# A change to a kernel

A Trainium2 kernel in Tile. Each change is traced through the code before it is run; then its result is given, and at the end why.

## The inputs

From the reference program:

~~~python
D_MODEL = 1024
BATCH = 1
SEQ = 512
DEPTH = 4
N_MIXERS = 3
GRID_W = 64
D_FF = -(-8 * D_MODEL // (3 * 256)) * 256
NORM_EPS = 1e-6
NEG_INF = -1e30
QBLK = 128
A_GROUPS = ((128, 1), (512, 4), (2048, 16))
A_NG = len(A_GROUPS)
A_HEAD_DIM = 64
A_HEADS = D_MODEL // A_HEAD_DIM
A_QKV = 3 * A_NG * A_HEADS * A_HEAD_DIM
B_HEAD_DIM = 128
B_HEADS = D_MODEL // B_HEAD_DIM
B_KV_HEADS = 2
B_ROPE_THETA = 10000.0
B_QKV = (B_HEADS + 2 * B_KV_HEADS) * B_HEAD_DIM
C_HEADS = 16
C_Q_LORA = 384
C_KV_LORA = 256
C_NOPE = 64
C_ROPE = 32
C_V = 64
C_ROPE_THETA = 10000.0
C_IN = C_Q_LORA + C_KV_LORA + C_ROPE
N_A = (DEPTH + 2) // 3
N_B = (DEPTH + 1) // 3
N_C = DEPTH // 3
kernel_name = 'hybrid_dilated_axial_mla_encoder'
_drawn_inputs = setup_inputs
def setup_inputs(seed: int = 0) -> dict:
    key = jax.random.key(seed)
    ks = jax.random.split(key, 20)
    f32 = jnp.float32
    def w(k, shape, fan_in):
        return jax.random.normal(k, shape, f32) * (fan_in ** -0.5)
    def g(k, shape):
        return 1.0 + 0.05 * jax.random.normal(k, shape, f32)
    return {
        'x': jax.random.normal(ks[0], (BATCH, SEQ, D_MODEL), f32),
        'norm_mix_pre': g(ks[1], (DEPTH, D_MODEL)),
        'norm_mix_post': g(ks[2], (DEPTH, D_MODEL)),
        'norm_ffn_pre': g(ks[3], (DEPTH, D_MODEL)),
        'norm_ffn_post': g(ks[4], (DEPTH, D_MODEL)),
        'ffn_wg': w(ks[5], (DEPTH, D_MODEL, D_FF), D_MODEL),
        'ffn_wu': w(ks[6], (DEPTH, D_MODEL, D_FF), D_MODEL),
        'ffn_wd': w(ks[7], (DEPTH, D_FF, D_MODEL), D_FF),
        'a_wqkv': w(ks[8], (N_A, D_MODEL, A_QKV), D_MODEL),
        'a_wo': w(ks[9], (N_A, A_HEADS * A_HEAD_DIM, D_MODEL), A_HEADS * A_HEAD_DIM),
        'b_wqkv': w(ks[10], (N_B, D_MODEL, B_QKV), D_MODEL),
        'b_qnorm': g(ks[11], (N_B, B_HEAD_DIM)),
        'b_knorm': g(ks[12], (N_B, B_HEAD_DIM)),
        'b_wo': w(ks[13], (N_B, B_HEADS * B_HEAD_DIM, D_MODEL), B_HEADS * B_HEAD_DIM),
        'c_win': w(ks[14], (N_C, D_MODEL, C_IN), D_MODEL),
        'c_qnorm': g(ks[15], (N_C, C_Q_LORA)),
        'c_kvnorm': g(ks[16], (N_C, C_KV_LORA)),
        'c_wuq': w(ks[17], (N_C, C_Q_LORA, C_HEADS * (C_NOPE + C_ROPE)), C_Q_LORA),
        'c_wukv': w(ks[18], (N_C, C_KV_LORA, C_HEADS * (C_NOPE + C_V)), C_KV_LORA),
        'c_wo': w(ks[19], (N_C, C_HEADS * C_V, D_MODEL), C_HEADS * C_V),
    }
def setup_inputs(seed=0):
    import zlib
    import numpy as np
    out = dict(_drawn_inputs(seed))
    spreads = {}
    factors = {'b_knorm': 2.848, 'c_qnorm': 8.0}
    for name, (base, spread) in spreads.items():
        noise = np.random.default_rng([zlib.crc32(name.encode()), seed]).standard_normal(out[name].shape)
        drawn = base * np.exp(spread * noise) if base else spread * noise
        out[name] = __import__('jax').numpy.asarray(drawn.astype(out[name].dtype))
    for name, factor in factors.items():
        out[name] = (out[name] * factor).astype(out[name].dtype)
    return out
~~~

## The kernel

This version passes the check below. Parts that the changes do not touch are left out, as marked.

~~~python
import math
from contextlib import ExitStack
import numpy as np
import concourse.bass as bass
import concourse.tile as tile
from concourse import mybir
from concourse.masks import make_identity
F32 = mybir.dt.float32
F32R = mybir.dt.float32r
AF = mybir.ActivationFunctionType
ALU = mybir.AluOpType
AX = mybir.AxisListType
P = 128
S = 512
D = 1024
NB = S // P
KD = D // P
# ... lines 18 to 25 left out
def _slope(g, h):
    n = A_NG * A_HEADS
    return float(np.float32(2.0 ** (-8.0 * (g * A_HEADS + h + 1) / n)))
def const_tables():
# ... lines 30 to 38 left out
    dist = np.concatenate([t0, t1, t2], axis=1)
# ... lines 40 to 43 left out
    t = np.arange(S)
    cs, sn = [], []
    for pos in (t // 64, t % 64):
        a = angles(pos, 64)
        c, s = np.cos(a), np.sin(a)
        cs += [c, c]
        sn += [-s, s]
    bcos = np.concatenate(cs, axis=1).astype(f)
# ... lines 52 to 56 left out
    sc = f(96.0 ** -0.5)
    cq = np.empty((P, S), f)
    cq[:64] = -sc
    cq[64:96] = -(ccos.T * sc)
    cq[96:] = -(csin.T * sc)
    return {
        "t_dist": dist,
# ... lines 64 to 68 left out
class Filler:
    def __init__(self, gen, done):
        self.gen, self.done, self.credit = gen, done, 0.0
    def step(self):
        c = next(self.gen, None)
        if c is None or c == "wait":
            self.credit = 0.0
            return False
        self.credit -= c
        return True
    def run(self, us):
        self.credit += us
        while self.credit > 0 and self.step():
            pass
    def until(self, key):
        while key not in self.done and self.step():
            pass
class Net:
    def __init__(self, ctx, tc, a):
        self.tc, self.nc, self.a = tc, tc.nc, a
# ... lines 89 to 95 stand in the diff
        self.ident = self.base.tile([P, P], F32, name="ident")
        make_identity(nc, self.ident)
        self.mhalf = self.base.tile([P, 8], F32, name="mhalf")
        nc.vector.memset(self.mhalf, -0.5)
        self.h = [self.base.tile([P, D], F32, name=f"h{t}") for t in range(NB)]
        self.yh = self.base.tile([P, KD, S + 64], F32R, name="yh")
        self.yl = self.base.tile([P, KD, S + 64], F32R, name="yl")
        self.n = 0
    def uid(self, s):
        self.n += 1
        return f"{s}_{self.n}"
    def bank(self, tag):
        return self.ps.tile([P, 512], F32, tag=tag, name=self.uid("ps" + tag))
    def split(self, hi, lo, src, eng=None):
        nc = self.nc
        nc.scalar.activation(hi, src, AF.Copy)
        (eng or nc.vector).tensor_tensor(lo, src, hi.bitcast(F32), op=ALU.subtract)
    def wtiles(self):
        raw = self.wp.tile([P, 1024], F32, tag="raw", name=self.uid("raw"), bufs=3)
        hi = self.wp.tile([P, 1024], F32R, tag="whi", name=self.uid("whi"))
        lo = self.wp.tile([P, 1024], F32R, tag="wlo", name=self.uid("wlo"))
        return raw, hi, lo
    def wload(self, src, shape):
        n = int(np.prod(shape))
        raw, hi, lo = self.wtiles()
        names = "abc"[: len(shape)]
        view = lambda x: x[:, :n].rearrange(
            f"p ({' '.join(names)}) -> p {' '.join(names)}", **dict(zip(names, shape)))
        self.nc.sync.dma_start(out=view(raw), in_=src)
        for c in (slice(0, n // 2), slice(n // 2, n)):
            self.split(hi[:, c], lo[:, c], raw[:, c])
        return view(hi), view(lo)
    def mm3(self, out, sh, sl, mh, ml, start, stop):
        nc = self.nc
        nc.tensor.matmul(out, sh, mh, start=start, stop=False)
        nc.tensor.matmul(out, sh, ml, start=False, stop=False)
        nc.tensor.matmul(out, sl, mh, start=False, stop=stop)
    def gain(self, row, pool, tag):
        g = pool.tile([P, D], F32, tag=tag, name=self.uid("gain"), bufs=1)
        self.nc.gpsimd.dma_start(out=g, in_=row.partition_broadcast(P))
        return g
    def rstd(self, ss, n, count):
        nc = self.nc
        v = self.small.tile([P, 8], F32, tag="var", name=self.uid("var"))
        nc.vector.tensor_scalar(v[:, :n], ss, 1.0 / count, EPS, op0=ALU.mult, op1=ALU.add)
        r = self.small.tile([P, 8], F32, tag="rstd", name=self.uid("rstd"))
        nc.gpsimd.tensor_tensor(r[:, :n], v[:, :n], self.mhalf[:, :n], op=ALU.pow)
        return r
    def pre_norm(self, t, gain):
# ... lines 145 to 148 left out
        for c in hv:
            ss.append(self.small.tile([P, 1], F32, tag="ss", name=self.uid("ss")))
# ... lines 151 to 153 left out
        v = self.small.tile([P, 1], F32, tag="v0", name=self.uid("v0"))
# ... lines 155 to 166 left out
    def norm_t(self, t, yn, wrap):
        for i, tag in enumerate(("p", "o")):
# ... lines 169 to 172 left out
            src = pt.rearrange("p (k t) -> p k t", k=4)
            ks = slice(4 * i, 4 * i + 4)
# ... lines 175 to 180 left out
        for _ in range(min(n, len(self.pending))):
            self.pending.pop(0)()
    def rows_out(self, yp, stat, nf, w, acc_in, final, late=None, R=3):
        nc = self.nc
        npair = nf // 2
        v0 = {}
# ... lines 187 to 194 left out
        def evac(t, half, bank):
# ... lines 196 to 205 left out
            src = bank
            if acc_in:
                nc.vector.tensor_tensor(y, bank, y, op=ALU.add)
                src = y
# ... lines 210 to 222 left out
        def one(bank, f, t, wt):
            sh, sl = stat(f)
            tb = slice(t * P, (t + 1) * P)
# ... lines 226 to 229 left out
        ws, banks = {}, {}
        if late is None:
            banks = {t: self.bank("aass"[t]) for t in range(NB)}
            for pr in range(npair):
                wt = load(0, pr)
# ... lines 235 to 255 left out
        banks = {t: self.bank("popo"[t]) for t in range(NB)}
        cut = npair - R if final is not None else npair
        for pr in range(cut):
            wt = load(1, pr)
# ... lines 260 to 281 left out
    def ffn(self, i, final):
        nc, tc = self.nc, self.tc
        wg, wu, wd = self.a["ffn_wg"][i], self.a["ffn_wu"][i], self.a["ffn_wd"][i]
        with ExitStack() as es:
            hp = es.enter_context(tc.tile_pool(name=self.uid("hp"), bufs=13, reuse_waits="tile"))
            yp = es.enter_context(tc.tile_pool(name=self.uid("yp"), bufs=1, reuse_waits="tile"))
            hT = {}
            def gate_up(fp):
                wt = {}
                def load(m):
                    w = (wg, wu)[m]
                    wt[m] = [self.wload(w[kk * 512:(kk + 1) * 512, fp * 256:(fp + 1) * 256]
                                        .rearrange("(k p) f -> p k f", p=P), (4, 256)) for kk in range(2)]
                def mm(m, j, ms):
                    for k in range(KD):
                        wh, wl = wt[m][k // 4]
                        self.mm3(bk[m][j][:, ms], wh[:, k % 4, j * P:(j + 1) * P], wl[:, k % 4, j * P:(j + 1) * P],
                                 self.yh[:, k, ms], self.yl[:, k, ms], k == 0, k == KD - 1)
                bk = [[self.bank(t) for t in ("a", "s")], [self.bank(t) for t in ("p", "o")]]
                if fp == 0:
                    self.flush(len(self.pending) - 2)
                    load(0)
                    mm(0, 0, slice(0, 256))
                    mm(0, 1, slice(0, 256))
                    self.flush(1)
                    load(1)
                    mm(1, 0, slice(0, 256))
                    self.flush(1)
                    mm(1, 1, slice(0, 256))
                    for m in range(2):
                        for j in range(2):
                            mm(m, j, slice(256, 512))
                else:
                    for m in range(2):
                        load(m)
                        for j in range(2):
                            mm(m, j, slice(0, 512))
                for j in range(2):
                    f = 2 * fp + j
                    sg = yp.tile([P, 512], F32, tag="sg", name=self.uid("sg"), bufs=2)
                    nc.scalar.activation(sg, bk[0][j], AF.Silu)
                    nc.vector.tensor_tensor(sg, sg, bk[1][j], op=ALU.mult)
                    ht = hp.tile([P, 2, 512], F32R, tag="hT", name=self.uid("hT"))
                    self.split(ht[:, 0, :], ht[:, 1, :], sg)
                    hT[f] = ht
            c1 = 12
            stat = lambda c: lambda f: (hT[c + f][:, 0, :], hT[c + f][:, 1, :])
            for fp in range(c1 // 2):
                gate_up(fp)
            acc = [yp.tile([P, D], F32, tag=f"y{t}", name=self.uid("y")) for t in range(NB)]
            for _ in self.rows_out(yp, stat(0), c1, wd[:c1 * P, :], acc, None):
                pass
            for fp in range(c1 // 2, NF // 2):
                gate_up(fp)
            for _ in self.rows_out(yp, stat(c1), NF - c1, wd[c1 * P:, :], acc, final):
                pass
    def mixer_a(self, j, final):
# ... lines 339 to 465 stand in the diff
            for i in range(2):
# ... lines 467 to 544 stand in the diff
            banks[g, s] = self.bank("aass"[n])
            for k in range(KD):
                qk_mm(banks[g, s], wts[g, s], slice(0, 256), k)
            self.flush(1)
# ... lines 549 to 604 stand in the diff
        nc = self.nc
        units = [(h, b) for h in heads for b in range(NB)]
        pr, ob, pt = {}, {}, {}
        def scores(h, b):
            q, k, v, vc, dst = get(h)
            qs = slice(b * P, (b + 1) * P)
            sp = self.bank("s")
            self.mm3(sp, q[0][:, qs], q[1][:, qs], k[0], k[1], True, True)
            m = self.small.tile([P, 1], F32, tag="m", name=self.uid("m"))
            nc.vector.tensor_reduce(m, sp, axis=AX.X, op=ALU.min)
            x = ap.tile([P, S], F32, tag="pr", name=self.uid("pr"), bufs=4 if G == 1 else 3)
            l = self.small.tile([P, 1], F32, tag="l", name=self.uid("l"))
            nc.scalar.activation(x, sp, AF.Exp, bias=m, scale=-1.0, accum_out=l)
            r = self.small.tile([P, 1], F32, tag="r", name=self.uid("r"))
            nc.vector.reciprocal(r, l)
            nc.gpsimd.tensor_scalar(x, x, r, 1.0, op0=ALU.mult, op1=ALU.mult)
            pr[h, b] = x
        def transposes(h, b):
            x = pr.pop((h, b))
            tp = self.bank("p")
            for c in range(NB):
                nc.tensor.transpose(tp[:, c * P:(c + 1) * P], x[:, c * P:(c + 1) * P], self.ident)
            i = b % G
            if i == 0:
                pt[h, b // G] = [ap.tile([P, NB, G * P], F32R, tag=f"pt{n}", name=self.uid("pt"), bufs=4 if G == 1 else 3)
                                 for n in range(2)]
            t = pt[h, b // G]
            qs = slice(i * P, (i + 1) * P)
            self.split(t[0][:, :, qs], t[1][:, :, qs], tp.rearrange("p (c q) -> p c q", c=NB))
        def values(h, b):
            if b % G != G - 1:
                return
            q, k, v, vc, dst = get(h)
            t = pt.pop((h, b // G))
            if b == G - 1:
                ob[h] = self.bank("o")
            qs = slice((b // G) * G * P, (b + 1) * P)
            for c in range(NB):
                self.mm3(ob[h][:M, qs], v[0][:, c, vc], v[1][:, c, vc], t[0][:, c, :], t[1][:, c, :],
                         c == 0, c == NB - 1)
            if b == NB - 1:
                self.split(dst[0], dst[1], ob.pop(h)[:M, :])
                self.odone.add(h)
        for n in range(len(units) + lv):
            if n < len(units):
                before(*units[n])
# ... lines 651 to 657 left out
    def mixer_tail(self, eo, es, w, final, ready, before_last=None, src=None):
        holder = {}
        def late():
            if before_last:
                before_last()
            es.close()
            holder["yp"] = eo.enter_context(self.tc.tile_pool(name=self.uid("yp"), bufs=1, reuse_waits="tile"))
        class YP:
            def tile(self, *a, **k):
                return holder["yp"].tile(*a, **k)
        def stat(f):
            assert ready(f), f
            return src(f) if src else (self.yh[:, f, :S], self.yl[:, f, :S])
        return Filler(self.rows_out(YP(), stat, KD, w, None, final, late), set())
    def mixer_b(self, j, final):
        nc, tc = self.nc, self.tc
        w = self.a["b_wqkv"][j]
        yh, yl = self.yh, self.yl
        eo = ExitStack()
        qo = eo.enter_context(tc.tile_pool(name=self.uid("bqo"), bufs=1, reuse_waits="tile"))
        qT = [qo.tile([P, 8, S], F32R, name=self.uid("qT")) for _ in range(2)]
        es = eo.enter_context(ExitStack())
        qp = es.enter_context(tc.tile_pool(name=self.uid("bqk"), bufs=1, reuse_waits="tile"))
        ap = es.enter_context(tc.tile_pool(name=self.uid("bpr"), bufs=2, reuse_waits="tile"))
# ... lines 682 to 685 left out
        for nm, src in (("c", "t_bcos"), ("s", "t_bsin")):
# ... lines 687 to 690 left out
        kpool = kp.enter_context(tc.tile_pool(name=self.uid("bk"), bufs=1, reuse_waits="tile"))
        for who, src, sc in (("k", "b_knorm", 1.0), ("q", "b_qnorm", -(P ** -0.5))):
# ... lines 693 to 704 left out
        def rope(bk, n, t, who, dst, d0):
# ... lines 706 to 711 left out
            xn = ap.tile([P, 4, P], F32, tag="xn", name=self.uid("xn"))[:, :n, :]
            nc.vector.tensor_tensor(xn, x, r[:, :n].unsqueeze(2).to_broadcast([P, n, P]), op=ALU.mult)
            xs = ap.tile([P, 4, P], F32, tag="xs", name=self.uid("xs"), bufs=1)[:, :n, :]
            x5 = xn.rearrange("p h (a s f) -> p h a s f", a=2, s=2)
            o5 = xs.rearrange("p h (a s f) -> p h a s f", a=2, s=2)
            st = tabs[who, "s"][:, t, :].rearrange("p (a s f) -> p a s f", a=2, s=2)
# ... lines 718 to 724 left out
            def tr():
                tp = self.bank("p")
# ... lines 727 to 732 left out
        done = set()
        def chunk(ci):
            c0 = (1024, 0, 512)[ci]
            wt = [self.wload(w[kk * 256:(kk + 1) * 256, c0:c0 + 512].rearrange("(k p) f -> p k f", p=P),
                             (2, 512)) for kk in range(4)]
            trs = []
            for t in range(NB):
                bk = self.bank("a")
                tb = slice(t * P, (t + 1) * P)
                for k in range(KD):
                    wh, wl = wt[k // 2]
# ... lines 744 to 765 left out
        ap2 = es.enter_context(tc.tile_pool(name=self.uid("bat"), bufs=2, reuse_waits="tile"))
        q0 = Filler(chunk(1), done)
# ... lines 768 to 770 left out
        self.odone = set()
# ... lines 772 to 775 left out
        wo = self.mixer_tail(eo, es, self.a["b_wo"][j], final, lambda f: f in self.odone,
                             src=lambda f: (qT[0][:, f, :], qT[1][:, f, :]))
# ... lines 778 to 788 left out
    def mixer_c(self, j, final):
# ... lines 790 to 792 left out
        yh, yl = self.yh, self.yl
        eo = ExitStack()
        es = eo.enter_context(ExitStack())
        cp = es.enter_context(tc.tile_pool(name=self.uid("cc"), bufs=1, reuse_waits="tile"))
        ap = es.enter_context(tc.tile_pool(name=self.uid("ca"), bufs=2, reuse_waits="tile"))
# ... lines 798 to 804 left out
        for k0, nm, n in ((0, "c_qnorm", 384), (3, "c_kvnorm", 256)):
# ... lines 806 to 818 left out
                xs = ap.tile([P, 32], F32, tag="xs", name=self.uid("xs"))
# ... lines 820 to 836 left out
        def chunk(ci):
            c0, n, kk = ((384, 288, 3), (0, 384, 2))[ci]
            wt = {}
# ... lines 840 to 843 left out
            for t in range(NB):
                bk = self.bank("a")
                tb = slice(t * P, (t + 1) * P)
                for k in range(KD):
                    wh, wl = wt[k - k % kk]
# ... lines 849 to 860 left out
        for _ in range(2):
            next(g)
            self.flush(1)
        for _ in g:
# ... lines 865 to 872 left out
        for _ in g:
# ... lines 874 to 876 left out
        done = set()
        def proj_kv(p):
            if p % 2 == 0:
                u = p // 2
                raw, hi, lo = self.wtiles()
                rv = raw.rearrange("p (k h c e) -> p k c h e", k=2, h=4, c=2)
# ... lines 883 to 892 left out
                for tp_ in range(2):
                    bk = self.bank("a")
                    for i in range(2):
                        t = 2 * tp_ + i
                        tb = slice(t * P, (t + 1) * P)
# ... lines 898 to 901 left out
                    src = bk.rearrange("p (c x e) -> p x c e", c=2, x=2)
# ... lines 903 to 916 left out
        def proj_q(p):
            raw, hi, lo = self.wtiles()
            rv = raw[:, :576].rearrange("p (k h e) -> p k h e", k=3, h=2)
# ... lines 920 to 937 left out
        for _ in proj_kv(0):
            pass
        rest.pop(0)()
        for _ in proj_q(0):
            pass
        def filler():
            for p in range(1, 8):
                while self.cstep < 8 * (p - 1):
                    yield "wait"
                yield from proj_kv(p)
                yield from proj_q(p)
        fill = Filler(filler(), done)
        self.cstep = 0
        fill.run(1.0)
        self.odone = set()
        def get(h):
            p, hh = divmod(h, 2)
            rows = slice(hh * 64, hh * 64 + 64)
            return (qT[h], kT[(p % 2) * 2 + hh], vq[p], rows, (yh[rows, p, :S], yl[rows, p, :S]))
        wo = self.mixer_tail(eo, es, a["c_wo"][j], final, lambda f: 2 * f + 1 in self.odone)
        def before(h, b):
            if b == 0:
                fill.until(h)
        def each(n, half):
            self.cstep = n + 1
            if n < 56:
                fill.run(0.42)
            elif n < 64:
                if n == 56:
                    fill.run(1e9)
                wo.run(0.5)
        self.dense(ap, range(C_HEADS), get, 64, 1, before, each)
        wo.run(1e9)
        eo.close()
    def run(self, stages):
        nc, a = self.nc, self.a
        self.dram = None
        for t in range(NB):
            nc.sync.dma_start(out=self.h[t], in_=a["x"][t * P:(t + 1) * P, :])
        def pre(st):
            kind, j, i = st
            return a["norm_ffn_pre" if kind == "F" else "norm_mix_pre"][i]
        def post(st):
            kind, j, i = st
            return a["norm_ffn_post" if kind == "F" else "norm_mix_post"][i]
        wrap = stages[0][0] == "A"
        self.pending = []
        with self.tc.tile_pool(name="gp", bufs=1, reuse_waits="tile") as gp:
            g = self.gain(pre(stages[0]), gp, "gpre")
            for t in range(NB):
                self.pending.append(lambda t=t, yn=self.pre_norm(t, g): self.norm_t(t, yn, wrap))
        for n, st in enumerate(stages):
            nxt = stages[n + 1] if n + 1 < len(stages) else None
            final = (post(st), pre(nxt) if nxt else None, bool(nxt) and nxt[0] == "A")
            kind, j, i = st
            run = {"F": self.ffn, "A": self.mixer_a, "B": self.mixer_b, "C": self.mixer_c}[kind]
            with ExitStack() as es:
                if kind in MANUAL:
                    es.enter_context(self.tc.manual_schedule(engines={mybir.EngineType.PE}))
                run(i if kind == "F" else j, final)
MANUAL = "AF"
STAGES = [("A", 0, 0), ("F", 0, 0), ("B", 0, 1), ("F", 0, 1), ("C", 0, 2), ("F", 0, 2), ("A", 1, 3), ("F", 0, 3)]
def net_kernel(tc, a, stages=STAGES):
# ... lines 1001 to 1007 stand in the diff
        "c_wukv", "c_wo"]
def kernel(**inputs):
    import concourse.bacc as bacc
    from concourse.bass_utils import run_bass_kernel_spmd
    nc = bacc.Bacc("TRN2", target_bir_lowering=False, num_devices=1)
    arrays = {n: np.ascontiguousarray(inputs[n]) for n in _INS}
    arrays["x"] = arrays["x"].reshape(S, D)
    arrays.update(const_tables())
    aps = {}
    for n, v in arrays.items():
        aps[n] = nc.dram_tensor(n, v.shape, mybir.dt.from_np(v.dtype), kind="ExternalInput").ap()
    aps["out"] = nc.dram_tensor("out", (S, D), F32, kind="ExternalOutput").ap()
    with tile.TileContext(nc, schedule_with_timeline_sim=True) as tc:
        net_kernel(tc, aps)
    r = run_bass_kernel_spmd(nc, [arrays], core_ids=[0])
    return r.results[0]["out"].reshape(1, S, D)
~~~

## The check

Each version is built for the chip and then run in the instruction-level simulator with its race detector on. The run must end, and the outputs must be finite and agree with the reference within bounds. A version can fail by a data race, a semaphore race, a deadlock, NaN or inf, wrong values, a read of memory that it has not written, or a refusal by the build. The simulator fills memory that was never written with NaN and refuses most reads of bytes that still belong to an earlier tile. Tile gives a tile its slot at its first write; tiles of one tag take their slots in the order in which the code first writes them, while other ready work may be reordered; a deadlock over slots is found when the kernel is built.

## Change 1, to the kernel above

~~~diff
--- before.py
+++ after.py
@@ -89,7 +89,7 @@
         nc = self.nc
         pool = lambda name, bufs, **k: ctx.enter_context(tc.tile_pool(name=name, bufs=bufs, **k))
         self.base = pool("base", 1)
-        self.wp = pool("wp", 5)
+        self.wp = pool("wp", 4)
         self.work = pool("work", 2)
         self.small = pool("small", 5)
         self.ps = pool("ps", 2, space=bass.MemoryType.PSUM)
@@ -339,127 +339,179 @@
         nc, tc = self.nc, self.tc
         w = self.a["a_wqkv"][j]
         yh, yl = self.yh, self.yl
-        scr = self.scr
         eo = ExitStack()
-        op = eo.enter_context(tc.tile_pool(name=self.uid("aot"), bufs=8, reuse_waits="tile"))
+        op = eo.enter_context(tc.tile_pool(name=self.uid("aot"), bufs=7, reuse_waits="tile"))
         es = eo.enter_context(ExitStack())
-        ap = es.enter_context(tc.tile_pool(name=self.uid("aat"), bufs=2, reuse_waits="tile"))
-        dist = ap.tile([P, 512], F32, tag="dist", name=self.uid("dist"), bufs=1)
+        ap = es.enter_context(tc.tile_pool(name=self.uid("aat"), bufs=1, reuse_waits="tile"))
+        dist = ap.tile([P, 512], F32, name=self.uid("dist"))
         nc.gpsimd.dma_start(out=dist, in_=self.a["t_dist"])
-        vt, qk, oT = {}, {}, {}
+        kd = [[ap.tile([P, NB, 2, P], F32R, name=self.uid("kd")) for _ in range(2)] for _ in range(2)]
+        for hh in range(2):
+            for x in kd[hh]:
+                for g in range(2):
+                    nc.gpsimd.memset(x[g * 64:g * 64 + 64, :, 1 - g, :].bitcast(F32), 0.0)
+        st, oT = {}, {}
         done = set()
-        def proj_v(u):
-            tiles = []
-            for _ in range(2):
-                v0 = ap.tile([P, NB, P], F32, tag="v0", name=self.uid("v0"), bufs=3)
-                v12 = ap.tile([P, 4, 2, P], F32, tag="v12", name=self.uid("v12"), bufs=3)
-                tiles.append((v0, v12))
-            for g in range(3):
-                c0 = 2 * 3072 + g * 1024 + u * 256
-                wt = [self.wload(w[kk * 512:(kk + 1) * 512, c0:c0 + 256]
-                                 .rearrange("(k p) f -> p k f", p=P), (4, 256)) for kk in range(2)]
-                for cp in range(2):
-                    bk = self.bank("a")
-                    for ci in range(2):
-                        c = 2 * cp + ci
-                        tb = slice(64 + c * P, 192 + c * P) if g == 0 else slice(c, S, 4)
-                        for k in range(KD):
-                            wh, wl = wt[k // 4]
-                            self.mm3(bk[:, ci * 256:(ci + 1) * 256], yh[:, k, tb], yl[:, k, tb],
-                                     wh[:, k % 4, :], wl[:, k % 4, :], k == 0, k == KD - 1)
-                            if k % 2:
-                                yield 0.65
-                    src = bk.rearrange("p (c x e) -> p x c e", c=2, x=2)
-                    for x in range(2):
-                        v0, v12 = tiles[x]
-                        dst = v0[:, 2 * cp:2 * cp + 2, :] if g == 0 else v12[:, 2 * cp:2 * cp + 2, g - 1, :]
-                        nc.scalar.activation(dst, src[:, x], AF.Copy)
-            vt[2 * u], vt[2 * u + 1] = tiles
-            done.add(("v", u))
+        self.odone = set()
+        self.unit = -1
+        new = lambda tag, shape, dt=F32R, bufs=1: ap.tile(shape, dt, tag=tag, name=self.uid(tag), bufs=bufs)
+        def wait(n):
+            while self.unit < n:
+                yield "wait"
+        def vproj(wt, tiles, tok):
+            for cp in range(2):
+                bk = self.bank("a")
+                for ci in range(2):
+                    tb = tok(2 * cp + ci)
+                    for k in range(KD):
+                        wh, wl = wt[k // 4]
+                        self.mm3(bk[:, ci * 256:(ci + 1) * 256], yh[:, k, tb], yl[:, k, tb],
+                                 wh[:, k % 4, :], wl[:, k % 4, :], k == 0, k == KD - 1)
+                        if k % 2:
+                            yield 0.65
+                t = tiles(cp)
+                cs = slice(2 * cp, 2 * cp + 2)
+                self.split(t[0][:, cs, :], t[1][:, cs, :], bk.rearrange("p (c e) -> p c e", c=2))
+        def proj_v0(u):
+            c0 = 2 * 3072 + u * 256
+            wt = [self.wload(w[kk * 512:(kk + 1) * 512, c0:c0 + 256]
+                             .rearrange("(k p) f -> p k f", p=P), (4, 256)) for kk in range(2)]
+            def tiles(cp):
+                if cp == 0:
+                    st["v0"] = [new(f"v0{i}", [P, NB, 256]) for i in range(2)]
+                return st["v0"]
+            g = vproj(wt, tiles, lambda c: slice(64 + c * P, 192 + c * P))
+            yield from gated(g, 8, 16 * u - 2)
+            done.add(("v0", u))
+        def proj_v12(p):
+            c0 = 2 * 3072 + 1024
+            wt = []
+            for kk in range(2):
+                raw, hi, lo = self.wtiles()
+                rv = raw.rearrange("p (k g c) -> p k g c", k=4, g=2)
+                for g in range(2):
+                    cg = c0 + g * 1024 + p * P
+                    nc.sync.dma_start(out=rv[:, :, g, :], in_=w[kk * 512:(kk + 1) * 512, cg:cg + P]
+                                      .rearrange("(k p) c -> p k c", p=P))
+                for c in (slice(0, 512), slice(512, 1024)):
+                    self.split(hi[:, c], lo[:, c], raw[:, c])
+                wt.append([x.rearrange("p (k f) -> p k f", k=4) for x in (hi, lo)])
+            def tiles(cp):
+                if cp == 0:
+                    st["v12"] = [new(f"v12{i}", [P, NB, 256]) for i in range(2)]
+                return st["v12"]
+            g = vproj(wt, tiles, lambda c: slice(c, S, 4))
+            yield from gated(g, 8, 8 * p + 2)
+            done.add(("v12", p))
+        def gated(gen, n, unit):
+            for i, c in enumerate(gen):
+                yield c
+                if i == n - 1:
+                    yield from wait(unit)
         def qk_load(g, s, p):
             c0 = s * 3072 + g * 1024 + p * P
             return self.wload(w[:, c0:c0 + P].rearrange("(k p) f -> p k f", p=P), (8, P))
         def qk_mm(bk, wt, ms, k):
             self.mm3(bk[:, ms], wt[0][:, k, :], wt[1][:, k, :], yh[:, k, ms], yl[:, k, ms], k == 0, k == KD - 1)
-        def qk_tiles(p):
-            q0 = ap.tile([P, S], F32, tag="q0", name=self.uid("q0"))
-            k0 = ap.tile([P, S], F32, tag="k0", name=self.uid("k0"))
-            q12 = ap.tile([P, 2, S], F32, tag="q12", name=self.uid("q12"))
-            k12 = ap.tile([P, 2, S], F32, tag="k12", name=self.uid("k12"))
-            qk[p] = (q0, k0, q12, k12)
-        def qk_evac(bk, g, s, p):
-            q0, k0, q12, k12 = qk[p]
-            if g == 0:
-                dst, src = (q0, k0)[s], bk
-            else:
-                dst = (q12, k12)[s][:, g - 1, :].rearrange("p (r l) -> p r l", r=4)
-                src = bk.rearrange("p (l r) -> p r l", r=4)
-            if s == 0:
-                nc.scalar.activation(dst, src, AF.Copy, scale=-0.125)
-            else:
-                nc.vector.tensor_copy(dst, src)
-        def proj_qk(p):
-            qk_tiles(p)
-            for g in range(3):
+        lower, upper = slice(0, 64), slice(64, P)
+        def lo_scaled(out, src, hi):
+            nc.vector.scalar_tensor_tensor(out, src, -0.125, hi.bitcast(F32), op0=ALU.mult, op1=ALU.subtract)
+        def qk_evac(bk, g, s):
+            for hh in range(2):
+                src = bk[hh * 64:hh * 64 + 64]
+                if g == 0 and s == 0:
+                    q = st["q", hh] = new(f"q{hh}", [P, S])
+                    nc.scalar.activation(q[lower], src, AF.Copy, scale=-0.125)
+                    lo_scaled(q[upper], src, q[lower])
+                elif g == 0:
+                    kh, kl = st["k", hh] = new(f"kh{hh}", [P, S]), new(f"kl{hh}", [P, S])
+                    nc.scalar.activation(kh[lower], src, AF.Copy)
+                    nc.scalar.activation(kh[upper], src, AF.Copy)
+                    nc.vector.tensor_tensor(kl[lower], src, kh[lower].bitcast(F32), op=ALU.subtract)
+                    nc.gpsimd.tensor_copy(kl[upper], kl[lower].bitcast(F32))
+                else:
+                    rows = (lower, upper)[g - 1]
+                    src = src.rearrange("p (l r) -> p r l", r=4)
+                    if s == 0:
+                        if g == 1:
+                            st["y", hh] = [new(f"y{hh}{i}", [P, S]) for i in range(2)]
+                        h, l = [x[rows].rearrange("p (r l) -> p r l", r=4) for x in st["y", hh]]
+                        nc.scalar.activation(h, src, AF.Copy, scale=-0.125)
+                        lo_scaled(l, src, h)
+                    else:
+                        self.split(kd[hh][0][rows, :, g - 1, :], kd[hh][1][rows, :, g - 1, :], src)
+        def proj_qk(p, g, s, unit):
+            wt = qk_load(g, s, p)
+            bk = self.bank("a")
+            for k in range(KD):
+                qk_mm(bk, wt, slice(0, S), k)
+                yield 0.65
+            yield from wait(unit)
+            qk_evac(bk, g, s)
+        def filler():
+            yield from proj_v0(0)
+            yield from proj_v12(0)
+            for p in range(1, 8):
                 for s in range(2):
-                    wt = qk_load(g, s, p)
-                    bk = self.bank("a")
-                    for k in range(KD):
-                        qk_mm(bk, wt, slice(0, S), k)
-                        yield 0.65
-                    qk_evac(bk, g, s, p)
-            done.add(("qk", p))
-        def filler():
-            yield from proj_v(0)
-            for p in range(1, 8):
-                yield from proj_qk(p)
+                    yield from proj_qk(p, 0, s, 8 * p - 5)
+                done.add(("x", p))
                 if p % 2 == 0:
-                    yield from proj_v(p // 2)
+                    yield from proj_v0(p // 2)
+                for g in (1, 2):
+                    for s in range(2):
+                        yield from proj_qk(p, g, s, 8 * p - 1)
+                done.add(("yz", p))
+                yield from proj_v12(p)
         def scores(p, hh, bp):
-            q0, k0, q12, k12 = qk[p]
             hd = 2 * p + hh
-            rows = slice(hh * 64, hh * 64 + 64)
             if hh == 0 and bp == 0:
-                st["ox", p] = ap.tile([P, 4, 132], F32, tag="ox", name=self.uid("ox"), bufs=1)
-                st["ml", p] = ap.tile([P, 2, 2, NB], F32, tag="ml", name=self.uid("ml"))
-            ox, ml = st["ox", p], st["ml", p]
-            if bp == 0:
-                bias = ap.tile([P, 512], F32, tag="bias", name=self.uid("bias"), bufs=1)
-                for c, g in ((slice(0, 256), 0), (slice(256, 384), 1), (slice(384, 512), 2)):
-                    nc.gpsimd.tensor_scalar(bias[:, c], dist[:, c], _slope(g, hd), 1.0, op0=ALU.mult, op1=ALU.mult)
-                st["bias"] = bias
+                st["xs", p] = ap.tile([P, NB, 4], F32, tag="xs", name=self.uid("xs"), bufs=2)
+                st["ml", p] = ap.tile([P, 2, 2, NB], F32, tag="ml", name=self.uid("ml"), bufs=2)
+            xs, ml = st["xs", p], st["ml", p]
+            if bp % 2 == 0:
+                bias = st["bias"] = new("bias", [P, 256], F32, 2)
+                parts = ((slice(0, 256), 0),) if bp == 0 else ((slice(0, 128), 1), (slice(128, 256), 2))
+                for c, g in parts:
+                    nc.gpsimd.tensor_scalar(bias[:, c], dist[:, (256 if bp else 0):][:, c], _slope(g, hd), 1.0,
+                                            op0=ALU.mult, op1=ALU.mult)
             bias = st["bias"]
             sp = self.bank("s")
-            pp = ap.tile([P, 2, 256], F32, tag="p", name=self.uid("p"), bufs=3)
+            pp = new("p", [P, 2, 256], F32, 3)
             todo = []
             for i in range(2):
                 b = 2 * (bp % 2) + i
+                qs = slice(b * P, (b + 1) * P)
                 if bp < 2:
                     lo, hi = (64 if b == 0 else 0), (192 if b == 3 else 256)
-                    ks = b * P - 64
-                    nc.tensor.matmul(sp[:, i * 256 + lo:i * 256 + hi], q0[rows, b * P:(b + 1) * P],
-                                     k0[rows, ks + lo:ks + hi], start=True, stop=True)
+                    ks = slice(b * P - 64 + lo, b * P - 64 + hi)
+                    out = sp[:, i * 256 + lo:i * 256 + hi]
+                    q, (kh, kl) = st["q", hh], st["k", hh]
+                    nc.tensor.matmul(out, q[:, qs], kh[:, ks], start=True, stop=False)
+                    nc.tensor.matmul(out, q[:, qs], kl[:, ks], start=False, stop=True)
                     m, l = ml[:, 0, hh, b:b + 1], ml[:, 1, hh, b:b + 1]
-                    bi = bias[:, lo:hi]
                     if lo:
                         nc.gpsimd.memset(pp[:, i, :lo], 0.0)
                     if hi < 256:
                         nc.gpsimd.memset(pp[:, i, hi:], 0.0)
                 else:
                     lo, hi = 0, 256
-                    for g in range(2):
-                        nc.tensor.matmul(sp[:, i * 256 + g * P:i * 256 + (g + 1) * P],
-                                         q12[rows, g, b * P:(b + 1) * P],
-                                         k12[rows, g, b * P:(b + 1) * P], start=True, stop=True)
-                    m, l = ox[:, b, 128 + hh:129 + hh], ox[:, b, 130 + hh:131 + hh]
-                    bi = bias[:, 256:]
-                todo.append((pp[:, i, lo:hi], sp[:, i * 256 + lo:i * 256 + hi], bi, m, l))
+                    out = sp[:, i * 256:(i + 1) * 256]
+                    q, k = st["y", hh], [x[:, b].rearrange("p g l -> p (g l)") for x in kd[hh]]
+                    self.mm3(out, q[0][:, qs], q[1][:, qs], k[0], k[1], True, True)
+                    m, l = xs[:, b, hh:hh + 1], xs[:, b, 2 + hh:3 + hh]
+                todo.append((pp[:, i, lo:hi], out, bias[:, lo:hi], m, l))
             for pb, s_, bi, m, l in todo:
                 nc.vector.tensor_tensor_reduce(out=pb, in0=s_, in1=bi, scale=1.0, scalar=3.0e38,
                                                op0=ALU.add, op1=ALU.min, accum_out=m)
             for pb, s_, bi, m, l in todo:
                 nc.scalar.activation(pb, pb, AF.Exp, bias=m, scale=-1.0, accum_out=l)
             st["p", p, hh, bp] = pp
+            if hh == 1 and bp == 3:
+                sc = self.scr[p % 2]
+                nc.gpsimd.dma_start(out=sc.rearrange("(l r) c -> l r c", r=4), in_=xs)
+                xn = ap.tile([P, NB, 4], F32, tag="xn", name=self.uid("xn"), bufs=2)
+                nc.gpsimd.dma_start(out=xn, in_=sc.rearrange("(b p) c -> p b c", p=P))
+                st["xn", p] = xn
         def transposes(p, hh, bp):
             pp = st.pop(("p", p, hh, bp))
             tp = self.bank("p")
@@ -467,78 +519,74 @@
                 for c in range(2):
                     nc.tensor.transpose(tp[:, (2 * i + c) * P:(2 * i + c + 1) * P],
                                         pp[:, i, c * P:(c + 1) * P], self.ident)
-            pT = ap.tile([P, 512], F32, tag="pT", name=self.uid("pT"), bufs=3)
-            if bp % 2:
-                nc.vector.tensor_copy(pT, tp)
-            else:
-                nc.scalar.activation(pT, tp, AF.Copy)
+            pT = [new(f"pT{i}", [P, 512], F32R, 2) for i in range(2)]
+            self.split(pT[0], pT[1], tp)
             st["pT", p, hh, bp] = pT
         def values(p, hh, bp):
             pT = st.pop(("pT", p, hh, bp))
-            v0, v12 = vt[p]
-            vc = slice(hh * 64, hh * 64 + 64)
-            if bp == 0:
+            if bp % 2 == 0:
                 st["o"] = self.bank("o")
             out = st["o"]
             for i in range(2):
                 b = 2 * (bp % 2) + i
                 for c in range(2):
-                    rhs = v0[:, (b - 1 + c) % 4, vc] if bp < 2 else v12[:, b, c, vc]
-                    nc.tensor.matmul(out[:, (bp // 2) * 256 + b * 64:(bp // 2) * 256 + (b + 1) * 64],
-                                     pT[:, (2 * i + c) * P:(2 * i + c + 1) * P], rhs,
-                                     start=(c == 0), stop=(c == 1))
-            if bp < 3:
-                return
-            ox = st["ox", p]
-            nc.scalar.activation(ox[:, :, vc], out[:, 256:].rearrange("p (r e) -> p r e", r=4), AF.Copy)
-            if hh == 0:
-                st["on", p] = ap.tile([P, 2, NB, 64], F32, tag="on", name=self.uid("on"), bufs=1)
-            nc.vector.tensor_copy(st["on", p][:, hh], out[:, :256].rearrange("p (b e) -> p b e", b=4))
-            if hh == 1:
-                sc = scr[p % 2]
-                nc.gpsimd.dma_start(out=sc.rearrange("(l r) c -> l r c", r=4), in_=ox)
-                xn = ap.tile([P, NB, 132], F32, tag="xn", name=self.uid("xn"))
-                nc.gpsimd.dma_start(out=xn, in_=sc.rearrange("(b p) c -> p b c", p=P))
-                st["xn", p] = xn
-        def combine(p):
-            xn, ml, on = st.pop(("xn", p)), st.pop(("ml", p)), st.pop(("on", p))
-            st.pop(("ox", p))
-            mx = xn[:, :, 128:130].rearrange("p b h -> p h b")
-            lx = xn[:, :, 130:132].rearrange("p b h -> p h b")
+                    if bp < 2:
+                        v, kb, e0 = st["v0"], (b - 1 + c) % 4, (p % 2) * P
+                    else:
+                        v, kb, e0 = st["v12"], b, c * P
+                    ec = slice(e0 + hh * 64, e0 + hh * 64 + 64)
+                    pc = slice((2 * i + c) * P, (2 * i + c + 1) * P)
+                    self.mm3(out[:64, b * P:(b + 1) * P], v[0][:, kb, ec], v[1][:, kb, ec],
+                             pT[0][:, pc], pT[1][:, pc], c == 0, c == 1)
+            rows = slice(hh * 64, hh * 64 + 64)
+            if bp == 1:
+                if hh == 0:
+                    oT[p] = op.tile([P, S], F32, tag="ot", name=self.uid("ot"))
+                nc.scalar.activation(oT[p][rows], out[:64], AF.Copy)
+            if bp == 3:
+                if hh == 0:
+                    st["op", p] = new("op", [P, S], F32)
+                nc.scalar.activation(st["op", p][rows].rearrange("p (l r) -> p l r", r=4),
+                                     out[:64].rearrange("p (r l) -> p l r", r=4), AF.Copy)
+        def weigh(p):
+            xn, ml = st.pop(("xn", p)), st.pop(("ml", p))
+            mx = xn[:, :, 0:2].rearrange("p b h -> p h b")
+            lx = xn[:, :, 2:4].rearrange("p b h -> p h b")
             sm = lambda s, sh: self.small.tile(sh, F32, tag=s, name=self.uid(s), bufs=2)
             mm = sm("mm", [P, 2, NB])
             nc.vector.tensor_tensor(mm, ml[:, 0], mx, op=ALU.min)
             dd = sm("dd", [P, 2, 2, NB])
-            nc.vector.tensor_tensor(dd[:, 0], mm, ml[:, 0], op=ALU.subtract)
-            nc.vector.tensor_tensor(dd[:, 1], mm, mx, op=ALU.subtract)
+            nc.vector.tensor_tensor(dd[:, :, 0], mm, ml[:, 0], op=ALU.subtract)
+            nc.vector.tensor_tensor(dd[:, :, 1], mm, mx, op=ALU.subtract)
             nc.scalar.activation(dd, dd, AF.Exp)
             tt = sm("tt", [P, 2, 2, NB])
-            nc.vector.tensor_tensor(tt[:, 0], dd[:, 0], ml[:, 1], op=ALU.mult)
-            nc.vector.tensor_tensor(tt[:, 1], dd[:, 1], lx, op=ALU.mult)
+            nc.vector.tensor_tensor(tt[:, 0], dd[:, :, 0], ml[:, 1], op=ALU.mult)
+            nc.vector.tensor_tensor(tt[:, 1], dd[:, :, 1], lx, op=ALU.mult)
             nc.vector.tensor_tensor(mm, tt[:, 0], tt[:, 1], op=ALU.add)
             nc.vector.reciprocal(mm, mm)
-            nc.vector.tensor_tensor(dd[:, 0], dd[:, 0], mm, op=ALU.mult)
-            nc.vector.tensor_tensor(dd[:, 1], dd[:, 1], mm, op=ALU.mult)
-            bc = lambda x: x.unsqueeze(3).to_broadcast([P, 2, NB, 64])
-            nc.vector.tensor_tensor(on, on, bc(dd[:, 0]), op=ALU.mult)
-            xo = xn[:, :, :128].rearrange("p b (h e) -> p h b e", h=2)
-            nc.vector.tensor_tensor(xo, xo, bc(dd[:, 1]), op=ALU.mult)
-            nc.vector.tensor_tensor(xo, xo, on, op=ALU.add)
-            st["xo", p] = xn
-        def o_transposes(p):
-            xn = st.pop(("xo", p))
+            nc.vector.tensor_tensor(dd, dd, mm.unsqueeze(2).to_broadcast([P, 2, 2, NB]), op=ALU.mult)
+            st["dd", p] = dd
+        def spread(p):
+            dd = st.pop(("dd", p))
             tp = self.bank("p")
-            for b in range(NB):
-                nc.tensor.transpose(tp[:, b * P:(b + 1) * P], xn[:, b, :128], self.ident)
-            if p < 7:
-                oT[p] = op.tile([P, S], F32, tag="ot", name=self.uid("ot"))
-                nc.scalar.activation(oT[p], tp, AF.Copy)
-            else:
-                self.split(yh[:, p, :S], yl[:, p, :S], tp)
-                self.odone.add(p)
-        st = {}
+            nc.tensor.transpose(tp[:16, :P], dd.rearrange("p h s b -> p (h s b)"), self.ident)
+            wr = self.small.tile([16, P], F32, tag="wr", name=self.uid("wr"), bufs=1)
+            nc.scalar.activation(wr, tp[:16, :P], AF.Copy)
+            wd = self.scw[p % 2]
+            nc.gpsimd.dma_start(out=wd, in_=wr)
+            wb = st["wb", p] = new("wb", [P, 2, S], F32)
+            for hh in range(2):
+                nc.gpsimd.dma_start(out=wb[hh * 64:hh * 64 + 64].rearrange("p s t -> p (s t)"),
+                                    in_=wd[hh * 8:hh * 8 + 8, :].rearrange("r c -> (r c)").partition_broadcast(64))
+        def combine(p):
+            wb, o, x = st.pop(("wb", p)), oT[p], st.pop(("op", p))
+            nc.gpsimd.tensor_tensor(x, x, wb[:, 1], op=ALU.mult)
+            nc.vector.tensor_tensor(o, o, wb[:, 0], op=ALU.mult)
+            nc.vector.tensor_tensor(o, o, x, op=ALU.add)
+        def out_split(p):
+            self.split(yh[:, p, :S], yl[:, p, :S], oT[p])
+            self.odone.add(p)
         self.flush(len(self.pending) - 2)
-        qk_tiles(0)
         banks, wts = {}, {}
         for n, (g, s) in enumerate(((0, 0), (0, 1), (1, 0), (1, 1))):
             wts[g, s] = qk_load(g, s, 0)
@@ -549,56 +597,62 @@
         for g, s in banks:
             for k in range(KD):
                 qk_mm(banks[g, s], wts[g, s], slice(256, S), k)
-            qk_evac(banks[g, s], g, s, 0)
+            qk_evac(banks[g, s], g, s)
         for s in range(2):
             wt = qk_load(2, s, 0)
             bk = self.bank("a")
             for k in range(KD):
                 qk_mm(bk, wt, slice(0, S), k)
-            qk_evac(bk, 2, s, 0)
-        done.add(("qk", 0))
+            qk_evac(bk, 2, s)
+        done.update((("x", 0), ("yz", 0)))
         fill = Filler(filler(), done)
         fill.run(6.0)
-        units = [(p, hh, bp) for p in range(8) for hh in range(2) for bp in range(4)]
+        units = [(p, hh, 2 * ph + i) for p in range(8) for ph in range(2) for hh in range(2) for i in range(2)]
         wo = None
+        def last():
+            combine(7)
+            out_split(7)
         for n in range(len(units) + 2):
             p, rem = divmod(n, 8)
+            if n == 60:
+                fill.run(1e9)
+                for q in range(6):
+                    out_split(q)
+                wo = self.mixer_tail(eo, es, self.a["a_wo"][j], final, lambda f: f in self.odone, last)
             if n < len(units):
-                fill.until(("qk", p))
+                if rem in (0, 4):
+                    fill.until((("x", "yz")[rem // 4], p))
                 scores(*units[n])
-            if p < 7:
-                per = (31.1 if p % 2 == 0 else 62.3) / 8
-                if p == 0:
-                    per += 31.1 / 8
-                part = per / 3
+                self.unit = n
+            if n >= 60:
+                part = 0.7
+            elif rem < 4:
+                part = (31.0 / 4 if p else 22.0 / 4) / 3
             else:
-                if wo is None:
-                    fill.run(1e9)
-                    for q in range(6):
-                        self.split(yh[:, q, :S], yl[:, q, :S], oT[q])
-                    self.odone = set(range(6))
-                    wo = self.mixer_tail(eo, es, self.a["a_wo"][j], final, lambda f: f in self.odone,
-                                         lambda: o_transposes(7))
-                part = 0.3
-            cur = fill if p < 7 else wo
+                part = (10.4 if p % 2 == 0 else 20.8) / 4 / 3
+            cur = wo or fill
             cur.run(part)
             if 1 <= n <= len(units):
                 transposes(*units[n - 1])
             cur.run(part)
             if n >= 2:
                 u = units[n - 2]
-                if u[1] == 0 and u[2] == 0:
-                    fill.until(("v", u[0] // 2))
+                if u[1] == 0 and u[2] in (0, 2):
+                    fill.until(("v0", u[0] // 2) if u[2] == 0 else ("v12", u[0]))
                 values(*u)
-            if rem == 4 and p > 0:
-                combine(p - 1)
-            if rem == 5 and p > 0:
-                o_transposes(p - 1)
-                if p == 7:
-                    self.split(yh[:, 6, :S], yl[:, 6, :S], oT[6])
-                    self.odone.add(6)
+            if p > 0 and p < 8:
+                if rem == 1:
+                    weigh(p - 1)
+                if rem == 2:
+                    spread(p - 1)
+                if rem == 4:
+                    combine(p - 1)
+                    if p == 7:
+                        out_split(6)
             cur.run(part)
-        combine(7)
+        weigh(7)
+        wo.run(3.0)
+        spread(7)
         wo.run(1e9)
         eo.close()
     def dense(self, ap, heads, get, M, G, before, each, lt=3, lv=5):
@@ -1001,7 +1055,8 @@
     with ExitStack() as ctx:
         net = Net(ctx, tc, a)
         dp = ctx.enter_context(tc.tile_pool(name="dram", bufs=1, space=bass.MemoryType.DRAM))
-        net.scr = [dp.tile([S, 132], F32, name=f"scr{i}") for i in range(2)]
+        net.scr = [dp.tile([S, 4], F32, name=f"scr{i}") for i in range(2)]
+        net.scw = [dp.tile([16, P], F32, name=f"scw{i}") for i in range(2)]
         net.run(stages)
 _INS = ["x", "norm_mix_pre", "norm_mix_post", "norm_ffn_pre", "norm_ffn_post", "ffn_wg", "ffn_wu", "ffn_wd",
         "a_wqkv", "a_wo", "b_wqkv", "b_qnorm", "b_knorm", "b_wo", "c_win", "c_qnorm", "c_kvnorm", "c_wuq",
~~~

### Trace

1. The diff in order.
 - `wp` goes from 5 to 4 bufs (tags whi, wlo).
 - `aot` goes from 8 to 7 bufs, and `aat` from 2 to 1.
 - New persistent `kd` tiles (4), memset on GpSimd. `st`, `self.odone` and `self.unit` move to the top.
 - `proj_v` becomes `proj_v0` and `proj_v12` over `vproj`, with F32R hi/lo tiles and `gated` waits.
 - `qk_evac` writes q, kh, kl, y and kd. `scores` packs K=128.
 - `transposes` makes hi/lo pT. `values` gives transposed output in `out[:64]`.
 - `combine` becomes `weigh`, `spread`, `combine`, `out_split`, with DRAM tiles `scw` and a smaller `scr`.
 - Unit order and main loop are rewritten.

2. `wp` with 4 bufs. The prologue loads four `wts` through `qk_load`, one hi/lo pair each: 4 of 4. In ffn, fp 0 does `load(0)` and `load(1)`, two `wload`s each: 4. Mixer B's `chunk` holds `for kk in range(4)`: 4. `proj_v0` and `proj_v12` hold 2. `rows_out`'s loads are left out. With nf=8 there are npair=4 loads per half, so the count stays within 4 on what is printed.

3. Does bufs=1 make the `kd` and `dist` tiles share a slot? Each has a unique `name=self.uid(...)` and no tag. Mixer B's two live `qT` tiles in a bufs=1 pool have that form, and `h` likewise, so they are separate slots.

4. Space, per partition. New `aat`: dist 2048, kd 16384, v0 8192, v12 8192, q 4096, kh/kl 8192, y 8192, bias 2048, p 6144, pT 8192, op 2048, wb 4096, xs/ml/xn 384: 78208. The old sum is about 67900. Growth is about 10.3 KiB, against 8192 saved in `wp` and 2048 in `aot`; `wr` adds 512. The net is a few hundred bytes. `work` and parts of `small` are unseen, so the total cannot be formed.

5. Can a filler gate make `until` return early? `until` stops when `step` sees "wait".
 - ("x",p) is asked at n=8p with unit 8p-1. Its gate is 8p-5, and the earlier v12(p-1) gate is 8p-6. Both pass.
 - ("yz",p) is asked at n=8p+4 with unit 8p+3. Its gate is 8p-1, and v0's is 16u-2=8p-2. Both pass.
 - ("v12",p) is asked at n=8p+6 with unit 8p+6; gate 8p+2.
 - ("v0",0) has gate -2 and unit starts at -1.
 At p=7, v12's gate is 58 and unit is 59 at n=60, so `fill.run(1e9)` drains. No key is missed.

6. Do single-buffered names get replaced too early? q/k of p replace p-1 after unit 8p-5, the last bp<2 unit of p-1. y and kd are rewritten after unit 8p-1, whose scores precede `self.unit = n`. v12(p-1)'s last read is `values` of unit 8p-1, at n=8p+1; gate 8p+2 follows it. v0(u-1)'s last read is unit 16u-5, at n=16u-3; gate 16u-2 follows it. `gated` waits after the eighth yield, which is cp 0's last, before `tiles(0)`. All old reads come earlier in PE order, so these slots form no cycle.

7. `aot`: eight tiles oT[0..7] in 7 slots. oT[7]'s first write is `values(7,0,1)`, unit 57, at n=59. oT[0]'s last reader is `out_split(0)`, at n=60, later in the code. Is that a cycle? The ACT evacuation to oT[7] waits for oT[0]. `out_split(0)` needs oT[0] (combine(0) at n=12) and the end of all yh reads, which are the PE fillers ahead of it. Those matmuls use "a" banks, v12 slots and weights; none needs oT[7]. Unit 58's `values` takes the second "o" bank. Unit 60 needs the stuck one, but comes later on PE. Only PE is manual, so ACT and DVE can take `out_split(0)` first. The wait resolves.

8. Scores arithmetic. q is [qh; ql], kh is repeated on both halves, kl likewise, so two matmuls give the full product. For the dilated groups, y holds g1 rows 0-63 and g2 rows 64-127. kd's zero blocks are `x[g*64:..., 1-g]`, and the data go to slot g-1: complementary, so every byte read is written. Bias columns 0:128 and 128:256 use dist 256:384 and 384:512: right. `lo_scaled` has one PSUM and one SBUF input, so the Trainium skill's hang rule for two SBUF inputs in different quadrants does not apply.

9. `gpsimd.tensor_copy(kl[upper], kl[lower]...)` moves partitions 0-63 to 64-127, and its input comes from VectorE through a tracked dependency. The skill does not say that unequal start partitions are refused on GpSimd. The kd memset through an F32 view is likewise unstated; zero is exact either way. Both remain small build risks.

10. Values. `out[:64, b*P:...]` groups finish c=0,1 before the next start, so a cleared bank flag harms no open sum; the PSUM page states that only bits are cleared. Four b blocks are filled over bp even/odd before the odd evacuation. v12 uses `kb=b`, `e0=c*P`, matching `p (k g c)`. v0 tile (b-1+c)%4 covers tokens bP-64+cP: right. The op evacuation maps (r l) to (l r): right.

11. Weights. xs has all 16 columns written by hh=1, bp=3, then goes through `scr` to xn. `dd` is [P,h,s,b]; the transpose gives rows h*8+s*4+b, and eight rows flatten to 1024 = (s,t), as `wb` wants. DRAM tiles are tracked. combine(p) at n=8p+12 follows op[p] (n=8p+9). wb[p+1] (n=8p+18) and op[p+1] (n=8p+15) follow combine(p).

12. Tail. Does `last()` run before `spread(7)` sets ("wb",7)? `wo` gets 6×2.1+3.0=15.6 us before that. The work ahead of `late()` is left out of print. f=6 becomes ready at n=60, after only 1.4 us of `wo`. If t 0-1 and t 2-3 each cover seven f at 0.65, 18.2 us would precede it, but that cannot be read.

13. No fault follows from the printed lines. The riskiest access is the first write of oT[7] into oT[0]'s slot, closed by `out_split(q)` at n=60 depending on `combine(q)` and earlier PE work. Unseen residues are the tail's `late()` point, the space total and operand rules. The forecast is a pass.

Verdict before the run: it passes the check (chance of passing: 76 in 100).

### Result

The version passed the check.

## Why change 1 passed

A near version read memory that it had not written, or went out of bounds:

~~~text
RuntimeError: Attempt to read data for sbuf tensor v00_262_1800 (id: 210) accessed memory that's potentially conflicting with
  - v00_90_646 (line 357, 
~~~

From that version to this one:

~~~diff
--- before.py
+++ after.py
@@ -382,5 +382,5 @@
                 return st["v0"]
             g = vproj(wt, tiles, lambda c: slice(64 + c * P, 192 + c * P))
-            yield from gated(g, 8, 16 * u - 3)
+            yield from gated(g, 8, 16 * u - 2)
             done.add(("v0", u))
         def proj_v12(p):
@@ -402,5 +402,5 @@
                 return st["v12"]
             g = vproj(wt, tiles, lambda c: slice(c, S, 4))
-            yield from gated(g, 8, 8 * p + 1)
+            yield from gated(g, 8, 8 * p + 2)
             done.add(("v12", p))
         def gated(gen, n, unit):
~~~

The place most easily broken is the rebinding of `st["v0"]`. `values` looks the tile up by that name when the code is traced, and `tiles(0)` replaces it once the filler passes its gate.

Units with `bp < 2` of pair 2u-1 end at 8(2u-1)+3 = 16u-5, and `values` takes that unit in trip 16u-3. In a trip, `self.unit = n` and two `cur.run(part)` calls come before `values(*u)`. With `16 * u - 3` the filler could therefore rebind in that same trip. `values` would then read the new tile for the old pair. For u=1, unit 11 is (1, 1, 1), which reads chunks 1, 2 and 3, while `cp == 0` writes only chunks 0 and 1.

The message fits: a read through `v00_262_1800` met bytes of `v00_90_646`, likely the tiles of u=1 and u=0. The message does not print the reading line. `yield from gated(g, 8, 16 * u - 2)` holds the rebinding until the following trip. `8 * p + 2` does the same for `st["v12"]`, last read in trip 8p+1; its failure alone is not run.

The deciding rule comes from the code, the refusal from the message.

On a chip. No chip run of this version is shown, and a pass in the simulator leaves that open.

The trace in hindsight. Step 6 decided it: it counts the last reads at n=16u-3 and n=8p+1 and sets both gates after them. It ends on "these slots form no cycle", though what the gate prevents is a read through the rebound name, and step 13 ranks oT[7] as riskier.

Step 4's "about 10.3 KiB" is false: 78208 - 67904 = 10304 bytes, or 10.06 KiB. Its net, 10304 + 512 - 10240 = 576 bytes, stands.

The pass settles, for the build and simulator, the space, the operand rules of step 9, the slot wait of step 7 and the `last()` order of step 12. Steps 2, 4 and 12 rested on left-out lines. Step 2 also counts `rows_out` at nf=8 alone: `ffn` calls it with `c1 = 12`, which makes npair 6, so "the count stays within 4" does not follow from the printed lines, and only the pass settles it. Step 1 says that `self.unit` moves to the top, but the diff adds it new.

To carry over. When a generator rebinds a single-buffered tile under a shared name, find the trip in which the last old read is traced and whether the generator runs before it in that trip. If it does, the gate must open only after that read is traced, here in a later trip.
